# A change to a kernel

A Trainium2 kernel in Tile. Each change is traced through the code before it is run; then its result is given, and at the end why.

## The inputs

From the reference program:

~~~python
D_MODEL = 1024
BATCH = 1
SEQ = 512
DEPTH = 2
CONV_DIM = 512
CONV_WIDTH = 3
RET_HEADS = 4
RET_HEAD_DIM = 128
RET_DIM = RET_HEADS * RET_HEAD_DIM
GLA_HEADS = 4
GLA_KEY_HEAD_DIM = 64
GLA_VAL_HEAD_DIM = 128
GLA_KEY_DIM = GLA_HEADS * GLA_KEY_HEAD_DIM
GLA_VAL_DIM = GLA_HEADS * GLA_VAL_HEAD_DIM
GLA_GATE_RANK = 16
GLA_GATE_TAU = 16.0
N_BRANCHES = 3
CHUNK = 64
D_FF = (((8 * D_MODEL + 2) // 3 + 255) // 256) * 256
ROPE_BASE = 10000.0
EPS = 1e-6
IN_COLS = 3 * CONV_DIM + 4 * RET_DIM + 2 * GLA_KEY_DIM + 2 * GLA_VAL_DIM + GLA_GATE_RANK + N_BRANCHES * D_MODEL
DEPTH_2 = 1
HEAD_DIM = 64
D_MIX = D_MODEL
N_HEADS_A = (D_MIX // 2) // HEAD_DIM
N_KV_A = 2
N_HEADS_B = (D_MIX // 2) // HEAD_DIM
DILATED_CONFIGS = ((128, 1), (512, 4), (2048, 16))
Q_BLOCK = 128
GRID_W = 64
ROPE_THETA = 10000.0
D_FF_2 = 2816
NEG_INF = -1e30
A_Q = N_HEADS_A * HEAD_DIM
A_KV = N_KV_A * HEAD_DIM
B_QKV = N_HEADS_B * HEAD_DIM
QKV_COLS = A_Q + 2 * A_KV + 3 * B_QKV
def setup_inputs(seed=0):
    out = dict(first_inputs(seed))
    for name, value in second_inputs(seed + 1).items():
        if name != "x":
            out[name + "_2"] = value
    return out
def setup_inputs(seed=0):
    import zlib
    import numpy as np
    out = dict(_drawn_inputs(seed))
    spreads = {}
    factors = {'ffn1_pre_g_2': 7.795,
     'ffn1_post_g_2': 8.0,
     'mix_pre_g_2': 4.294,
     'mix_post_g_2': 21.3,
     'q_norm_g_2': 8.0,
     'k_norm_g_2': 8.0,
     'ffn2_pre_g_2': 36.863,
     'ffn2_post_g_2': 51.389}
    for name, (base, spread) in spreads.items():
        noise = np.random.default_rng([zlib.crc32(name.encode()), seed]).standard_normal(out[name].shape)
        drawn = base * np.exp(spread * noise) if base else spread * noise
        out[name] = __import__('jax').numpy.asarray(drawn.astype(out[name].dtype))
    for name, factor in factors.items():
        out[name] = (out[name] * factor).astype(out[name].dtype)
    return out
~~~

## The kernel

This version passes the check below. Parts that the changes do not touch are left out, as marked.

~~~python
from contextlib import ExitStack
import numpy as np
import concourse.bass as bass
import concourse.tile as tile
from concourse import mybir
from concourse._compat import with_exitstack
F32 = mybir.dt.float32
F32R = mybir.dt.float32r
I32 = mybir.dt.int32
AF = mybir.ActivationFunctionType
ALU = mybir.AluOpType
AX = mybir.AxisListType
# ... lines 13 to 16 left out
PHASES = ("mix0", "ffn0", "mix1", "ffn1", "f1", "att", "f2")
# ... lines 18 to 46 left out
def plan(phases):
    out = []
    for p in phases:
# ... lines 50 to 52 left out
            out += plan_mix(p)
        if p in ("ffn0", "ffn1", "f1", "f2"):
            out += plan_ffn(p)
    return out
def pack(units, mats):
    w = np.empty((len(units), 128, 1024), np.float32)
    for u, d in enumerate(units):
        m = mats[d[1]]
        if d[0] == "T":
            j = d[2]
            src = m[:, j * 128:(j + 1) * 128]
            w[u] = src.reshape(8, 128, 128).transpose(1, 0, 2).reshape(128, 1024)
        elif d[0] == "tok":
            _, _, h, k = d
            src = m[k * 128:(k + 2) * 128, h * 512:(h + 1) * 512]
            w[u] = src.reshape(2, 128, 512).transpose(1, 0, 2).reshape(128, 1024)
        elif d[0] == "pair":
            j = d[2]
            src = m[:, j * 128:(j + 2) * 128]
            w[u] = src.reshape(4, 128, 2, 128).transpose(1, 2, 0, 3).reshape(128, 1024)
    return w
class Kern:
    LA = 3
    def __init__(self, ctx, tc, phases, t):
        self.tc, self.nc, self.phases, self.t = tc, tc.nc, phases, t
        nc = self.nc
        self.units = plan(phases)
        self.u_prep = 0
        self.u_dma = 0
        self.raws = {}
        self.u_next = 0
# ... lines 84 to 94 stand in the diff
    def tmp(self, shape, dt=F32):
        return self.p_t.tile(shape, dt, name="tm", tag="t")
    def tiny(self, n=4, dt=F32):
        return self.p_m.tile([128, n], dt, name="ti", tag="m")
    def psum(self):
        return self.p_ps.tile([128, 512], F32, name="pp", tag="p")
    def setup(self):
        nc, c = self.nc, self.const
        self.x = [c.tile([128, D], F32, name=f"x{b}") for b in range(4)]
        xin = self.t["x"]
        self.eps1 = c.tile([128, 1], F32, name="eps1")
        self.one = c.tile([128, 1], F32, name="one")
        self.dum = c.tile([128, 1], F32, name="dum")
        nc.vector.memset(self.eps1, EPS)
        nc.vector.memset(self.one, 1.0)
        self.table(AF.Sqrt)
        for b in range(4):
            nc.sync.dma_start(out=self.x[b], in_=xin[b * 128:(b + 1) * 128, :])
            if b == 0:
                self.first_gain = self.gain(GAINS[self.phases[0]][0], nc.sync)
            self.load_raw((0, 1, 3, 3)[b])
        self.ht = [c.tile([128, 2, KD, 256], F32R, name=f"ht{i}") for i in range(2)]
        self.ident = c.tile([128, 128], F32, name="ident")
        nc.scalar.dma_start(out=self.ident, in_=self.t["ident"])
        self.eps4 = c.tile([128, 1], F32, name="eps4")
        nc.vector.memset(self.eps4, 4 * EPS)
        self.junk = c.tile([128, 512], F32, name="junk")
        if "att" in self.phases:
            self.bones = c.tile([128, 128], F32, name="bones")
            nc.vector.memset(self.bones, 0.0)
            for a in range(2):
                nc.vector.memset(self.bones[64 * a:64 * a + 64, 64 * a:64 * a + 64], 1.0)
            self.qkg = c.tile([128, 2], F32, name="qkg")
            nc.gpsimd.dma_start(out=self.qkg, in_=self.t["qk_gain"])
            self.rq = c.tile([128, 4, 2, 4], F32, name="rq")
# ... lines 130 to 149 stand in the diff
        return g
    def table(self, func):
        self.nc.scalar.activation(out=self.dum, in_=self.one, func=func)
    def load_raw(self, upto):
        while self.u_dma < min(upto, len(self.units)):
            r = self.p_raw.tile([128, 1024], F32, name="raw", tag="raw")
            self.nc.sync.dma_start(out=r, in_=self.t["w"][self.u_dma])
            self.raws[self.u_dma] = r
            self.u_dma += 1
    def prep(self, upto):
        nc = self.nc
        while self.u_prep < min(upto, len(self.units)):
            u = self.u_prep
            self.load_raw(u + 4)
            raw = self.raws.pop(u)
            hi = self.slot([128, 1024], F32R)
            lo = self.slot([128, 1024], F32R)
            nc.scalar.copy(out=hi, in_=raw)
            nc.vector.tensor_tensor(out=lo, in0=raw, in1=hi, op=ALU.subtract)
            self.wtiles[u] = (hi, lo)
            self.u_prep += 1
    def weight(self, want, la=None):
        u = self.u_next
        assert self.units[u][:len(want)] == want, (self.units[u], want)
        self.prep(u + 1 + (self.LA if la is None else la))
        self.u_next += 1
        return self.wtiles.pop(u)
    def tick(self, n=1):
        for _ in range(n):
            for g in list(self.bg):
                if next(g, "end") == "end":
# ... lines 181 to 184 left out
    def hT(self, i, k, half=None):
        t = self.ht[i]
        return t[:, :, k, :] if half is None else t[:, half, k, :]
# ... lines 188 to 204 left out
        ps = self.psum()
# ... lines 206 to 210 left out
        ps = self.psum()
# ... lines 212 to 217 left out
    def first_units(self, items, trans):
        ws, pss = [], []
        n = len(items)
        for half in range(2):
            for i, (want, evac) in enumerate(items):
                if half == 0:
                    ws.append(self.weight(want, la=n - 1 - i))
                    pss.append(self.psum())
# ... lines 226 to 246 left out
        ps = self.psum()
# ... lines 248 to 262 left out
        for c, ps in enumerate(pss):
# ... lines 264 to 270 left out
    def add2(self, ss):
        s1 = self.tiny(1)
        self.nc.vector.tensor_tensor(out=s1, in0=ss[:, 0:1], in1=ss[:, 1:2], op=ALU.add)
# ... lines 274 to 280 left out
    def begin(self, items):
        wpre = self.first_gain
        del self.first_gain
# ... lines 284 to 296 left out
    def out_half0(self, name, lhs, ks, f0, first, last, wpost, c, key):
        nc = self.nc
        ws = [self.weight(("tok", name, 0, k), la=max(self.LA, 4)) for k in ks[::2]]
        for b in range(4):
# ... lines 301 to 306 left out
            else:
                nc.vector.tensor_tensor(out=f, in0=ps, in1=f, op=ALU.add)
# ... lines 309 to 322 left out
    def finish(self, name, lhs, ks, f0, f1, start, wpost, c, wpre, items):
# ... lines 324 to 326 left out
        nxt = 0 if wpre is None else len(items)
# ... lines 328 to 333 left out
        def chain(b, tr):
# ... lines 335 to 337 left out
            u1 = self.tmp([128, 512])
# ... lines 339 to 342 left out
            if b and wpre is not None:
# ... lines 344 to 346 left out
            nc.vector.scalar_tensor_tensor(out=x0, in0=f0[b // 2][:, b % 2, :], scalar=r[:, 0:1], in1=x0, op0=ALU.mult, op1=ALU.add)
            if wpre is None:
                nc.sync.dma_start(out=self.t["out"][b * 128:(b + 1) * 128, 0:512], in_=x0)
            nc.vector.scalar_tensor_tensor(out=x1, in0=u1, scalar=r[:, 0:1], in1=x1, op0=ALU.mult, op1=ALU.add)
            if wpre is None:
# ... lines 352 to 375 left out
        for b in (1, 2, 3):
            if b >= 2 and wpre is not None:
# ... lines 378 to 381 left out
            else:
                mm(b, 0, nk)
            if b <= 2:
                self.prep(self.u_next + max(0, nxt - 2 + b))
            g = chain(b, tr)
            next(g, None)
        if wpre is None:
            return
        def last():
            hs[3] = self.slot([128, D])
            for c in range(2):
                self.make_h(hs[3], 3, c, r2s[3], wpre)
            self.split_h(3, self.transp(hs[3]))
        self.first_units(items, {0: lambda: next(g, None), 1: lambda: next(g, None), 2: last})
@with_exitstack
def block_kernel(ctx, tc, phases, t):
    K = Kern(ctx, tc, phases, t)
    with tc.manual_schedule():
        K.setup()
        run_phases(K)
GAINS = {"mix0": (0, 1), "ffn0": (2, 3), "mix1": (4, 5), "ffn1": (6, 7), "f1": (8, 9), "att": (10, 11), "f2": (12, 13)}
TWO_PI = 2.0 * np.pi
def parts(v, bits=12, n=3):
    out = []
    for _ in range(n - 1):
        e = np.floor(np.log2(abs(v))) if v else 0.0
        q = 2.0 ** (e - bits + 1)
        out.append(float(np.round(v / q) * q))
        v = v - out[-1]
    return out + [float(np.float32(v))]
def rotary_tables(K):
# ... lines 413 to 418 stand in the diff
    nc.gpsimd.dma_start(out=invf, in_=K.t["inv_freq"])
    ang = K.slot([128, 2, 512])
    a, t = ang[:, 0, :], ang[:, 1, :]
    w = K.slot([128, 2, 512])
    q, acc = w[:, 0, :], w[:, 1, :]
    M = 1.5 * 2.0 ** 23
    nc.vector.tensor_copy(out=a, in_=pos)
    ts(out=a, in0=a, scalar1=invf[:, 0:1], scalar2=None, op0=ALU.mult)
    yield
    def rnd(out, src, f):
        ts(out=out, in0=src, scalar1=float(f), scalar2=M, op0=ALU.mult, op1=ALU.add)
        ts(out=out, in0=out, scalar1=M, scalar2=None, op0=ALU.subtract)
    nc.vector.memset(acc, 0.0)
    for unit in (2.0 ** 20, 2.0 ** 10):
        rnd(q, a, 1.0 / unit)
        stt(out=a, in0=q, scalar=-unit, in1=a, op0=ALU.mult, op1=ALU.add)
        f = unit / TWO_PI
        c1, c2, c3 = parts(f - np.round(f))
        yield
        v = pos.bitcast(F32)
        ts(out=v, in0=q, scalar1=c1, scalar2=None, op0=ALU.mult)
        rnd(t, v, 1.0)
        nc.vector.tensor_tensor(out=v, in0=v, in1=t, op=ALU.subtract)
        yield
        stt(out=v, in0=q, scalar=c2, in1=v, op0=ALU.mult, op1=ALU.add)
        stt(out=v, in0=q, scalar=c3, in1=v, op0=ALU.mult, op1=ALU.add)
        nc.vector.tensor_tensor(out=acc, in0=acc, in1=v, op=ALU.add)
        yield
    rnd(t, acc, 1.0)
    nc.vector.tensor_tensor(out=acc, in0=acc, in1=t, op=ALU.subtract)
    def reduce(x):
        rnd(q, x, 1.0 / TWO_PI)
        for p in parts(TWO_PI):
            stt(out=x, in0=q, scalar=-p, in1=x, op0=ALU.mult, op1=ALU.add)
    reduce(a)
    yield
    stt(out=a, in0=acc, scalar=float(TWO_PI), in1=a, op0=ALU.mult, op1=ALU.add)
    reduce(a)
    yield
    ts(out=t, in0=a, scalar1=float(np.pi / 2), scalar2=None, op0=ALU.add)
    reduce(t)
    lim = 3.1415925
    for x, dst in ((t, 0), (a, 1)):
        ts(out=x, in0=x, scalar1=lim, scalar2=-lim, op0=ALU.min, op1=ALU.max)
        nc.scalar.activation(out=K.cs[:, dst, :], in_=x, func=AF.Sin)
    ts(out=K.cs[:, 1, :], in0=K.cs[:, 1, :], scalar1=invf[:, 1:2], scalar2=None, op0=ALU.mult)
class Mix:
    def __init__(self, K, tag):
        self.K, self.tag, self.l = K, tag, int(tag[3])
        self.qk = [None, None]
    def to_qk(self, which, p):
        def evac(ps):
            if self.qk[p] is None:
                self.qk[p] = self.K.slot([128, 2, 512])
            self.K.nc.scalar.activation(out=self.qk[p][:, which, :], in_=ps, func=AF.Copy, scale=0.125 if which == 0 else 1.0)
        return evac
    def items(self):
        return [(("T", self.tag + n, p), self.to_qk(w, p)) for w, n in enumerate(("gq", "gk")) for p in range(2)]
    def unit_tok(self, name, evac):
        K = self.K
        pss = [K.psum() for _ in range(4)]
        for k in range(0, 8, 2):
            w = K.weight(("tok", self.tag + name, 0, k))
            for kk in range(2):
                for b in range(4):
                    half, o = divmod(b, 2)
                    s = slice(o * 128, o * 128 + 128)
                    K.mm_tok(pss[b], (K.ht[0][:, half, k + kk, s], K.ht[1][:, half, k + kk, s]), w, kk, k + kk == 0, k + kk == 7)
            if k == 6:
                for b in range(4):
                    evac(b, pss[b])
            K.tick()
    def ga(self):
# ... lines 492 to 497 stand in the diff
        self.ga_wt = w
    def ga_mm(self):
        K, nc = self.K, self.K.nc
        ps = K.psum()
        for k in range(8):
            for i in range(2):
                nc.tensor.matmul(out=ps[0:32, :], lhsT=self.ga_wt[:, k, :], rhs=K.hT(i, k), start=k == 0 and i == 0, stop=k == 7 and i == 1)
        self.gat = K.tmp([32, 512])
        nc.scalar.copy(out=self.gat, in_=ps[0:32, :])
# ... lines 507 to 517 stand in the diff
            nc.scalar.activation(out=e, in_=e, func=AF.Exp)
            nc.scalar.activation(out=e, in_=e, func=AF.Ln, bias=K.one)
            yield
# ... lines 521 to 528 stand in the diff
        S, SO = [], [K.slot([128, 4, 256]) for _ in range(3)]
        for p in range(2):
            S.append(K.slot([128, 8, 128]))
            nc.gpsimd.memset(S[p], 0.0)
        self.S, self.SO = S, SO
        SC = 1.0 / 16.0
        for p in range(2):
            q, k, cum = self.qk[p][:, 0, :], self.qk[p][:, 1, :], cum2[:, p, :]
            QB = K.slot([128, 4, 2, 128])
            nc.gpsimd.memset(QB, 0.0)
            KO = K.slot([128, 6, 128])
            E = K.tmp([128, 512])
            tb = K.tiny(8)
            tot = cum.rearrange("p (b t) -> p b t", b=4)[:, :, 127:128]
            ts(out=tb[:, 0:4], in0=tot.rearrange("p b o -> p (b o)"), scalar1=SC, scalar2=None, op0=ALU.mult)
            nc.scalar.activation(out=E, in_=cum, func=AF.Exp, scale=SC)
            nc.scalar.activation(out=tb[:, 4:8], in_=tb[:, 0:4], func=AF.Exp)
            for h in range(2):
                r = slice(64 * h, 64 * h + 64)
                v = lambda x: x[r, 128:512].rearrange("p (b t) -> p b t", b=3)
                tt(out=QB[r, 1:4, h, :], in0=v(q), in1=v(E), op=ALU.mult)
            E2 = K.tmp([128, 512])
            for b in range(3):
                s = slice(b * 128, (b + 1) * 128)
                nc.scalar.activation(out=E2[:, s], in_=cum[:, s], func=AF.Exp, scale=-SC, bias=tb[:, b:b + 1])
            yield
            pos = {(0, 1): 0, (1, 2): 1, (2, 3): 2, (0, 2): 3, (0, 3): 4, (1, 3): 5}
            tt(out=KO[:, 0:3, :].rearrange("p b t -> p (b t)"), in0=k[:, 0:384], in1=E2[:, 0:384], op=ALU.mult)
            ts(out=KO[:, 3, :], in0=KO[:, 0, :], scalar1=tb[:, 5:6], scalar2=None, op0=ALU.mult)
            ts(out=KO[:, 4, :], in0=KO[:, 3, :], scalar1=tb[:, 6:7], scalar2=None, op0=ALU.mult)
            ts(out=KO[:, 5, :], in0=KO[:, 1, :], scalar1=tb[:, 6:7], scalar2=None, op0=ALU.mult)
# ... lines 560 to 571 left out
            for n in range(9):
                if n < 8:
                    b = 1 << max(n - 1, 0)
                    i = n % 2
                    kt = k if n == 0 else KT[:, i, :]
                    seg = lambda x: x.rearrange("p (s w t) -> p s w t", w=2, t=b)
                    if n >= 1:
                        Dt = K.tmp([128, 512])
                        c4, d4 = seg(cum), seg(Dt)
                        ns = 512 // (2 * b)
                        if n == 1:
                            tt(out=d4[:, :, 0, :], in0=c4[:, :, 1, :], in1=c4[:, :, 0, :], op=ALU.subtract)
                            nc.scalar.activation(out=d4[:, :, 0, :], in_=d4[:, :, 0, :], func=AF.Exp, scale=SC)
                            nc.scalar.copy(out=seg(kt)[:, :, 1, :], in_=seg(k)[:, :, 1, :])
                        else:
                            ref = c4[:, :, 0, b - 1:b].to_broadcast([128, ns, b])
                            tt(out=d4[:, :, 0, :], in0=ref, in1=c4[:, :, 0, :], op=ALU.subtract)
                            tt(out=d4[:, :, 1, :], in0=c4[:, :, 1, :], in1=ref, op=ALU.subtract)
                            nc.scalar.activation(out=Dt, in_=Dt, func=AF.Exp, scale=SC)
                    w = 0 if n == 0 else 1
                    for h in range(2):
                        r = slice(64 * h, 64 * h + 64)
                        o = QT[r, i, :, h, :].rearrange("p c (s t) -> p c s t", t=b)
                        x = q[r].rearrange("p (c s w t) -> p c s w t", c=4, w=2, t=b)[:, :, :, w, :]
                        if n < 2:
                            nc.scalar.copy(out=o, in_=x)
                        else:
                            y = Dt[r].rearrange("p (c s w t) -> p c s w t", c=4, w=2, t=b)[:, :, :, w, :]
                            tt(out=o, in0=x, in1=y, op=ALU.mult)
                    if n >= 1:
                        tt(out=seg(kt)[:, :, 0, :], in0=seg(k)[:, :, 0, :], in1=d4[:, :, 0, :], op=ALU.mult)
                if prev is not None:
                    pn, pkt, pi, pb, pw = prev
                    ps = K.psum()
                    for c in range(4):
# ... lines 607 to 613 stand in the diff
                yield
        self.qk = None
        self.yc = [K.slot([128, 2, 4, 128]) for _ in range(2)]
        pss, ss = [], K.tiny(16)
        for h in range(4):
            p, a = divmod(h, 2)
            ps = K.psum()
            for ib in range(4):
                for jb in range(ib + 1):
                    if jb == ib:
                        lh = S[p][:, ib * 2 + a, :]
                    else:
                        m = p * 6 + pos[(jb, ib)]
                        lh = SO[m // 4][:, m % 4, a * 128:(a + 1) * 128]
                    nc.tensor.matmul(out=ps[:, ib * 128:(ib + 1) * 128], lhsT=lh,
                                     rhs=self.gv[jb // 2][:, jb % 2, h * 128:(h + 1) * 128], start=jb == 0, stop=jb == ib)
            self.head_out(ps, self.yc, h)
            yield
        self.gv = self.S = self.SO = None
    def head_out(self, ps, y, h):
        K, nc = self.K, self.K.nc
        ss = K.tiny(4)
        for b in range(4):
            nc.scalar.activation(out=K.junk[:, 0:128], in_=ps[:, b * 128:(b + 1) * 128], func=AF.Square, accum_out=ss[:, b:b + 1])
        r = K.rstd(ss, 4, 128)
        for i in range(2):
            nc.vector.tensor_tensor(out=y[i][:, :, h, :], in0=ps[:, i * 256:(i + 1) * 256].rearrange("p (b t) -> p b t", b=2),
                                    in1=r[:, 2 * i:2 * i + 2].rearrange("p (b o) -> p b o", o=1).to_broadcast([128, 2, 128]), op=ALU.mult)
    def center_v(self, b, ps):
        K, nc = self.K, self.K.nc
        if b == 0:
# ... lines 645 to 647 left out
        nc.vector.tensor_reduce(out=m, in_=v, axis=AX.X, op=ALU.add)
        nc.vector.tensor_scalar(out=m, in0=m, scalar1=1.0 / 128, scalar2=None, op0=ALU.mult)
        nc.vector.tensor_tensor(out=self.rv[b // 2][:, b % 2, :].rearrange("p (h d) -> p h d", h=4), in0=v,
                                in1=m.rearrange("p (h o) -> p h o", o=1).to_broadcast([128, 4, 128]), op=ALU.subtract)
    def rotate(self, h, which):
        def evac(ps):
# ... lines 654 to 656 left out
            t1, t2 = K.tmp([128, 512]), K.tmp([128, 512])
            nc.vector.tensor_tensor(out=t1, in0=ps, in1=K.cs[:, 0, :], op=ALU.mult)
            for a, b in ((0, 64), (64, 0)):
                nc.vector.tensor_tensor(out=t2[a:a + 64, :], in0=ps[b:b + 64, :], in1=K.cs[a:a + 64, 1, :], op=ALU.mult)
            nc.gpsimd.tensor_tensor(out=self.rqk[h][:, which, :], in0=t1, in1=t2, op=ALU.add)
        return evac
    def retention(self):
        K, nc = self.K, self.K.nc
        mask = [K.slot([128, 2, 512]) for _ in range(2)]
        for i in range(2):
            nc.gpsimd.dma_start(out=mask[i], in_=K.t["ret_mask"][i])
        self.yb = [K.slot([128, 2, 4, 128]) for _ in range(2)]
        yield
        for h in range(4):
            mk = mask[h // 2][:, h % 2, :]
            q, k = self.rqk[h][:, 0, :], self.rqk[h][:, 1, :]
            SA, SB = K.slot([128, 1024]), K.tmp([128, 512])
            where = {0: (SA, 0), 1: (SA, 512), 2: (SB, 0), 3: (SB, 256)}
            for jb in range(4):
                n = 512 - 128 * jb
                ps = K.psum()
                nc.tensor.matmul(out=ps[:, 0:n], lhsT=k[:, jb * 128:(jb + 1) * 128], rhs=q[:, jb * 128:], start=True, stop=True)
                t, o = where[jb]
                nc.vector.tensor_tensor(out=t[:, o:o + n], in0=ps[:, 0:n], in1=mk[:, 0:n], op=ALU.mult)
            self.rqk[h] = None
            yield
            ps = K.psum()
            for ib in range(4):
                for jb in range(ib + 1):
                    t, o = where[jb]
                    c = o + (ib - jb) * 128
                    nc.tensor.matmul(out=ps[:, ib * 128:(ib + 1) * 128], lhsT=t[:, c:c + 128],
                                     rhs=self.rv[jb // 2][:, jb % 2, h * 128:(h + 1) * 128], start=jb == 0, stop=jb == ib)
            self.head_out(ps, self.yb, h)
            yield
        self.rv = None
    def conv_u(self, i):
        def evac(ps):
            self.cu = self.K.tmp([128, 512])
            self.K.nc.scalar.copy(out=self.cu, in_=ps)
        return evac
# ... lines 698 to 704 stand in the diff
            for s in (1, 2):
                nc.vector.scalar_tensor_tensor(out=y[:, s:], in0=z[:, :512 - s], scalar=w[:, 3 * i + 2 - s:3 * i + 3 - s], in1=y[:, s:],
                                               op0=ALU.mult, op1=ALU.add)
            self.cu = y
        return evac
    def conv_b(self, i):
        def evac(ps):
            K, nc = self.K, self.K.nc
            y = self.cu
            nc.vector.tensor_tensor(out=y, in0=ps, in1=y, op=ALU.mult)
            t = K.slot([128, 2, 512], F32R)
            nc.scalar.copy(out=t[:, 0, :], in_=y)
            nc.vector.tensor_tensor(out=t[:, 1, :], in0=y, in1=t[:, 0, :], op=ALU.subtract)
            self.ya.append(t)
        return evac
    def gate_out(self, name, y, gain):
        K, nc = self.K, self.K.nc
        w = K.tmp([128, 512])
        nc.gpsimd.dma_start(out=w, in_=K.t["gn"][2 * self.l + gain:2 * self.l + gain + 1, :].broadcast_to([128, 512]))
        Y = [[K.slot([128, 4, 256], F32R) for _ in range(2)] for _ in range(2)]
        def evac(b, ps):
            s = K.tmp([128, 512])
            nc.scalar.activation(out=s, in_=ps, func=AF.Sigmoid)
            nc.vector.tensor_tensor(out=s, in0=ps, in1=s, op=ALU.mult)
            nc.gpsimd.tensor_tensor(out=s, in0=s, in1=w, op=ALU.mult)
            yb = y[b // 2][:, b % 2].rearrange("p h d -> p (h d)")
            nc.vector.tensor_tensor(out=yb, in0=yb, in1=s, op=ALU.mult)
        def later():
            yield
            for b in range(4):
                ps = K.psum()
# ... lines 736 to 746 left out
        K.bg.append(g)
        return Y, g
    def gated(self, br, rhs, n):
        K, nc = self.K, self.K.nc
        width = 512 // n
        for j in range(0, 8, 2):
            sg = []
            def evac(ps):
                s = K.tmp([128, 512])
                nc.scalar.activation(out=s, in_=ps, func=AF.Sigmoid)
                sg.append(s)
# ... lines 758 to 760 left out
            if br == "a":
                self.merged.append(K.slot([128, 2, 512]))
            mg = self.merged[j // 2]
            for jj in range(2):
                ps = K.psum()
                for s in range(n):
                    o = ps[:, s * width:(s + 1) * width]
                    for k in range(4):
                        a, b = (x[:, (jj * 4 + k) * 128:(jj * 4 + k + 1) * 128] for x in (hi, lo))
                        nc.tensor.matmul(out=o, lhsT=a, rhs=rhs(0, k, s), start=k == 0, stop=False)
                        nc.tensor.matmul(out=o, lhsT=a, rhs=rhs(1, k, s), start=False, stop=False)
                        nc.tensor.matmul(out=o, lhsT=b, rhs=rhs(0, k, s), start=False, stop=k == 3)
                m = mg[:, jj, :]
                if br == "a":
                    nc.vector.tensor_tensor(out=m, in0=ps, in1=sg[jj], op=ALU.mult)
                    continue
                nc.vector.tensor_tensor(out=sg[jj], in0=ps, in1=sg[jj], op=ALU.mult)
                if br == "b":
                    nc.gpsimd.tensor_tensor(out=m, in0=m, in1=sg[jj], op=ALU.add)
                else:
                    t = K.slot([128, 2, 512], F32R)
                    nc.vector.tensor_tensor(out=m, in0=m, in1=sg[jj], op=ALU.add)
                    nc.scalar.copy(out=t[:, 0, :], in_=m)
                    nc.vector.tensor_tensor(out=t[:, 1, :], in0=m, in1=t[:, 0, :], op=ALU.subtract)
                    self.m3.append(t)
            K.tick()
    def run(self, nxt):
        K, tag = self.K, self.tag
        K.ss = {}
        self.ga()
        self.ga_mm()
        self.gv = [K.slot([128, 2, 512]) for _ in range(2)]
        gla = self.gla()
        K.bg.append(gla)
        self.unit_tok("gv", lambda b, ps: K.nc.scalar.copy(out=self.gv[b // 2][:, b % 2, :], in_=ps))
        self.ya = []
        for i in range(4):
# ... lines 798 to 808 stand in the diff
        self.merged = []
        self.gated("a", lambda i, k, s: self.ya[k][:, i, :], 1)
        self.ya = None
        K.drain(ret)
        Yb, gb = self.gate_out("rg", self.yb, 0)
        Yc, gc = self.gate_out("gr", self.yc, 1)
        K.drain(gb)
        self.gated("b", lambda i, k, s: Yb[s][i][:, k, :], 2)
        K.drain(gc)
        self.m3 = []
        wpost = K.gain(GAINS[tag][1])
        wpre = K.gain(nxt[0]) if nxt else None
        self.gated("c", lambda i, k, s: Yc[s][i][:, k, :], 2)
        del Yb, Yc
        self.merged = None
        lhs = lambda k, b: (self.m3[k][:, 0, b * 128:(b + 1) * 128], self.m3[k][:, 1, b * 128:(b + 1) * 128])
        f0 = [K.slot([128, 2, 512]) for _ in range(2)]
        ks = list(range(8))
        K.out_half0(tag + "out", lhs, ks, f0, True, True, wpost, 1, tag)
        f1 = [K.psum() for _ in range(4)]
        K.finish(tag + "out", lhs, ks, f0, f1, True, wpost, 1, wpre, nxt[1] if nxt else None)
class Att:
    SWAP = [(i + 16) % 32 for i in range(32)]
    def __init__(self, K):
        self.K, self.tag = K, "att"
        self.QS, self.ropes = {}, []
    def load(self):
        K, nc = self.K, self.K.nc
        self.tabA = K.slot([128, 2, 512])
        nc.gpsimd.dma_start(out=self.tabA, in_=K.t["rope_a"])
    def items(self):
# ... lines 840 to 857 left out
    def norm_rope(self, isk, j):
        def evac(ps):
            K, nc = self.K, self.K.nc
            sq, y = K.tmp([128, 512]), K.tmp([128, 512])
# ... lines 862 to 865 left out
            def rest():
# ... lines 867 to 884 left out
                nc.vector.tensor_tensor(out=y, in0=y, in1=sq, op=ALU.add)
                if isk:
                    self.KA = (K.slot([128, 2, 512], F32R), K.tmp([128, 512], F32R))
# ... lines 888 to 892 left out
            self.ropes.append(g)
            K.bg.append(g)
        return evac
    def keep_va(self, ps):
        K, nc = self.K, self.K.nc
        v = K.tmp([128, 512])
# ... lines 899 to 907 left out
        self.ropes.append(g)
        K.bg.append(g)
    def split_v(self, ps, dst):
        v = ps.rearrange("p (g d) -> p g d", d=64)
        self.K.nc.scalar.copy(out=dst[:, :, 0:64], in_=v)
        self.K.nc.vector.tensor_tensor(out=dst[:, :, 64:128], in0=v, in1=dst[:, :, 0:64], op=ALU.subtract)
    def rope_b(self, isk, j):
        def evac(ps):
            K, nc = self.K, self.K.nc
            t1, t2 = K.tmp([128, 512]), K.tmp([128, 512])
# ... lines 918 to 920 left out
            nc.gpsimd.tensor_tensor(out=t1, in0=t1, in1=t2, op=ALU.add)
# ... lines 922 to 934 left out
            self.ropes.append(g)
            K.bg.append(g)
        return evac
    def qk(self, st):
        K, nc = self.K, self.K.nc
# ... lines 940 to 942 left out
        for i in range(2):
# ... lines 944 to 947 left out
            st["s"].append(ps)
    def softmax(self, st):
        K, nc = self.K, self.K.nc
        P = st["p"] = K.slot([128, 2, 512])
        m = K.tiny(8)
        for i, ps in enumerate(st["s"]):
            if st["mask"] is None:
                nc.vector.tensor_reduce(out=m[:, i:i + 1], in_=ps, axis=AX.X, op=ALU.max)
            else:
                o = 384 - 128 * (2 * st["half"] + i)
                nc.vector.tensor_tensor_reduce(out=P[:, i, :], in0=ps, in1=st["mask"][:, o:o + 512], scale=1.0, scalar=-3e38,
                                               op0=ALU.add, op1=ALU.max, accum_out=m[:, i:i + 1])
        if st["mask"] is None:
# ... lines 961 to 963 left out
        for i, ps in enumerate(st["s"]):
            src, sc = (ps, st["r"][:, i:i + 1]) if st["mask"] is None else (P[:, i, :], 0.125)
            nc.scalar.activation(out=P[:, i, :], in_=src, func=AF.Exp, scale=sc, bias=m[:, 2 + i:3 + i], accum_out=m[:, 4 + i:5 + i])
        st["m"] = m
        del st["s"]
# ... lines 969 to 973 left out
    def turn(self, st):
        K, nc = self.K, self.K.nc
# ... lines 976 to 979 left out
        for i in range(2):
# ... lines 981 to 983 left out
            st["tr"].append(ps)
    def turn_hi(self, st):
        for i, ps in enumerate(st["tr"]):
# ... lines 987 to 989 left out
        for i, ps in enumerate(st.pop("tr")):
# ... lines 991 to 993 left out
        K, nc = self.K, self.K.nc
# ... lines 995 to 1001 left out
    def pv_out(self, st):
        if st["half"] == 0:
            return
        K, nc = self.K, self.K.nc
        a = st["a"]
        r, o = slice(64 * a, 64 * a + 64), slice(64 - 64 * a, 128 - 64 * a)
        if a == 0:
            self.y = K.tmp([128, 512])
        y = self.y
        nc.scalar.copy(out=y[r, :], in_=self.O[o, :])
        nc.vector.tensor_tensor(out=y[r, :], in0=self.O[r, :], in1=y[r, :], op=ALU.add)
# ... lines 1013 to 1018 left out
        K = self.K
# ... lines 1020 to 1049 left out
    def run(self, nxt):
        K, nc = self.K, self.K.nc
        K.ss = {}
        K.LA = 2
# ... lines 1054 to 1072 left out
        A, B = [], []
        for t in range(4):
            for a in range(2):
                for half in range(2):
                    def late_a(t=t, a=a, half=half):
                        r = dict(q=self.QS[t], kh=self.KA[0][:, a, :], kl=self.KA[1], r=K.rq[:, t, a, 2 * half:2 * half + 2])
                        if a and half:
                            self.QS.pop(t)
                        return r
                    A.append(dict(late=late_a, a=a, half=half, mask=None, k=t, v=lambda jb, a=a: self.VA[:, jb * 2 + a, :]))
                    def late_b(t=t, a=a, half=half):
                        while t not in self.QB or t not in self.KB:
                            if next(fill, "end") == "end":
                                K.tick()
                        r = dict(q=self.QB[t], kh=self.KB[t][0][:, a, :], kl=self.KB[t][1])
                        if a and half:
                            self.QB.pop(t)
                            self.KB.pop(t)
                        return r
                    B.append(dict(late=late_b, a=a, half=half, mask=0, k=4 + t, v=lambda jb, h=2 * t + a: VB[jb][:, h, :]))
        fill = units((0, 1))
        self.steps(A, fill, lambda i: 1)
        for _ in fill:
            pass
        self.KA = self.VA = None
        mask = K.slot([128, 896])
        nc.gpsimd.dma_start(out=mask, in_=K.t["dil_mask"])
        for st in B:
            st["mask"] = mask
        lhs = lambda k, b: (self.heads[k][:, 0, b * 128:(b + 1) * 128], self.heads[k][:, 1, b * 128:(b + 1) * 128])
        f0 = [None, None]
# ... lines 1104 to 1109 stand in the diff
        fill = fill_b()
        self.steps(B, fill, lambda i: 1 + (i >= 16))
        for _ in fill:
            pass
        VB[:] = [None] * 4
        mask = None
        wpost = K.gain(GAINS["att"][1])
        wpre = K.gain(nxt[0]) if nxt else None
        K.LA = 3
        K.out_half0("attout", lhs, (4, 5, 6, 7), f0, False, True, wpost, 1, "att")
        f1 = [K.psum() for _ in range(4)]
        K.finish("attout", lhs, list(range(8)), f0, f1, True, wpost, 1, wpre, nxt[1] if nxt else None)
class Ffn:
    def __init__(self, K, tag):
        self.K, self.tag = K, tag
        self.p = {}
        self.sil = {}
    def gate(self, j):
        def evac(ps):
            s = self.K.tmp([128, 512])
            self.K.nc.scalar.activation(out=s, in_=ps, func=AF.Silu)
            self.sil[j] = s
        return evac
    def up(self, j):
        def evac(ps):
            K, nc = self.K, self.K.nc
            s = self.sil.pop(j)
            nc.vector.tensor_tensor(out=s, in0=ps, in1=s, op=ALU.mult)
            p = K.slot([128, 2, 512], F32R)
            nc.scalar.copy(out=p[:, 0, :], in_=s)
            nc.vector.tensor_tensor(out=p[:, 1, :], in0=s, in1=p[:, 0, :], op=ALU.subtract)
# ... lines 1141 to 1148 left out
    def run(self, nxt):
        K, tag = self.K, self.tag
# ... lines 1151 to 1154 left out
        for ci, n in enumerate(FF_CHUNKS):
# ... lines 1156 to 1168 left out
            else:
# ... lines 1170 to 1177 left out
                for k in ks:
                    del self.p[k]
            j0 += n
def run_phases(K):
    K.ss = {}
    objs = []
    for p in K.phases:
        objs.append(Mix(K, p) if p.startswith("mix") else Att(K) if p == "att" else Ffn(K, p))
    if any(p.startswith("mix") for p in K.phases):
        K.bg.append(rotary_tables(K))
    K.begin(objs[0].items())
    for i, o in enumerate(objs):
        nxt = (GAINS[K.phases[i + 1]][0], objs[i + 1].items()) if i + 1 < len(objs) else None
# ... lines 1191 to 1193 left out
def host_layout(inp, phases):
# ... lines 1195 to 1224 left out
    out = {"x": a["x"][0], "w": pack(plan(phases), mats), "gains": gains, "ident": np.eye(128, dtype=np.float32)}
    if any(p.startswith("mix") for p in phases):
        out.update(mix_layout(a, mats))
    if "att" in phases:
        out.update(att_layout(a))
    return out
def att_layout(a):
# ... lines 1232 to 1247 left out
    mask = np.where(cnt > 0, 8.0 * np.log(np.maximum(cnt, 1)), -1e30).astype(np.float32)
    gain = np.stack([np.tile(a["q_norm_g_2"][0], 2), np.tile(a["k_norm_g_2"][0], 2)], 1)
    return {"rope_a": two(ra), "rope_b": two(rb), "dil_mask": mask, "qk_gain": gain}
B_ORDER = np.concatenate([np.arange(0, 16), np.arange(32, 48), np.arange(16, 32), np.arange(48, 64)])
def mix_layout(a, mats):
# ... lines 1253 to 1261 left out
    mask = np.zeros((128, 8, 64), np.int32)
    for n in range(8):
# ... lines 1264 to 1266 left out
        if n == 0:
            mask[:, n] = j == i
        elif n == 1:
            mask[:, n] = (j == i) | (j == i - 1)
        else:
            mask[:, n] = (j // (2 * b) == i // (2 * b)) & (j % (2 * b) < b)
# ... lines 1273 to 1277 left out
    return {"mix_small": small, "ga_w": ga, "gn": gn, "a2": a["gla_w_a2"], "positions": a["positions"].reshape(1, 512),
            "inv_freq": np.stack([inv, sign], 1).astype(np.float32), "gla_mask": mask, "ret_mask": ret}
def build(arrays, phases):
# ... lines 1281 to 1284 left out
    with tile.TileContext(nc) as tc:
        block_kernel(tc, phases, t)
# ... lines 1287 to 1293 left out
~~~

## The check

Each version is built for the chip and then run in the instruction-level simulator with its race detector on. The run must end, and the outputs must be finite and agree with the reference within bounds. A version can fail by a data race, a semaphore race, a deadlock, NaN or inf, wrong values, a read of memory that it has not written, or a refusal by the build. The simulator fills memory that was never written with NaN and refuses most reads of bytes that still belong to an earlier tile. Tile gives a tile its slot at its first write; tiles of one tag take their slots in the order in which the code first writes them, while other ready work may be reordered; a deadlock over slots is found when the kernel is built.

## Change 1, to the kernel above

~~~diff
--- before.py
+++ after.py
@@ -84,11 +84,13 @@
         self.wtiles = {}
         pool = lambda name, bufs, **kw: ctx.enter_context(tc.tile_pool(name=name, bufs=bufs, **kw))
         self.const = pool("const", 1)
-        self.p_s = pool("s", 29)
+        self.p_s = pool("s", 31)
         self.p_t = pool("t", 8)
         self.p_raw = pool("raw", 3)
         self.p_m = pool("m", 16)
         self.p_ps = pool("ps", 8, space=bass.MemoryType.PSUM)
+        self.dram = pool("dram", 1, space=bass.MemoryType.DRAM)
+        self.cs = self.cs_dram = None
         self.bg = []
     def slot(self, shape, dt=F32):
         return self.p_s.tile(shape, dt, name="sl", tag="s")
@@ -130,20 +132,8 @@
             self.eps64 = c.tile([128, 1], F32, name="eps64")
             nc.vector.memset(self.eps64, 64 * EPS)
         if any(p.startswith("mix") for p in self.phases):
-            self.ones = c.tile([128, 128], F32, name="ones")
-            nc.vector.memset(self.ones, 1.0)
-            self.gmask = c.tile([128, 8, 64], I32, name="gmask")
-            nc.gpsimd.dma_start(out=self.gmask, in_=self.t["gla_mask"])
-            self.mixc, self.ga_w, self.a2 = [], [], []
-            for l in range(2):
-                m = c.tile([128, 16], F32, name=f"mixc{l}")
-                nc.gpsimd.dma_start(out=m, in_=self.t["mix_small"][l])
-                self.mixc.append(m)
-                a2 = c.tile([32, 256], F32, name=f"a2{l}")
-                for i in range(2):
-                    nc.gpsimd.dma_start(out=a2[16 * i:16 * i + 16, :], in_=self.t["a2"][l])
-                self.a2.append(a2)
-            self.cs = c.tile([128, 2, 512], F32, name="cs")
+            self.mixc = c.tile([128, 2, 16], F32, name="mixc")
+            nc.gpsimd.dma_start(out=self.mixc, in_=self.t["mix_small"].rearrange("l p c -> p l c"))
     def gain(self, i, queue=None):
         g = self.slot([128, D])
         (queue or self.nc.gpsimd).dma_start(out=g, in_=self.t["gains"][i:i + 1, :].broadcast_to([128, D]))
@@ -413,6 +403,7 @@
     nc = K.nc
     ts = nc.vector.tensor_scalar
     stt = nc.vector.scalar_tensor_tensor
+    K.cs = K.slot([128, 2, 512])
     pos = K.slot([128, 512], I32)
     nc.gpsimd.dma_start(out=pos, in_=K.t["positions"].broadcast_to([128, 512]))
     invf = K.tiny(2)
@@ -492,6 +483,9 @@
         K, nc = self.K, self.K.nc
         raw = K.tmp([128, 8, 16])
         nc.gpsimd.dma_start(out=raw, in_=K.t["ga_w"][self.l])
+        self.a2 = K.tmp([32, 256])
+        for i in range(2):
+            nc.gpsimd.dma_start(out=self.a2[16 * i:16 * i + 16, :], in_=K.t["a2"][self.l])
         w = K.tmp([128, 8, 32], F32R)
         nc.vector.tensor_copy(out=w[:, :, 0:16], in_=raw)
         nc.vector.tensor_tensor(out=w[:, :, 16:32], in0=raw, in1=w[:, :, 0:16], op=ALU.subtract)
@@ -507,11 +501,13 @@
     def gla(self):
         K, nc = self.K, self.K.nc
         tt, ts, stt = nc.vector.tensor_tensor, nc.vector.tensor_scalar, nc.vector.scalar_tensor_tensor
-        ba = K.mixc[self.l][:, 12:14]
+        ones = K.tmp([128, 128])
+        nc.gpsimd.memset(ones, 1.0)
+        ba = K.mixc[:, self.l, 12:14]
         cum2 = K.slot([128, 2, 512])
         for p in range(2):
             ps = K.psum()
-            nc.tensor.matmul(out=ps, lhsT=K.a2[self.l][:, p * 128:(p + 1) * 128], rhs=self.gat, start=True, stop=True)
+            nc.tensor.matmul(out=ps, lhsT=self.a2[:, p * 128:(p + 1) * 128], rhs=self.gat, start=True, stop=True)
             z, e = K.tmp([128, 512]), K.tmp([128, 512])
             nc.scalar.activation(out=z, in_=ps, func=AF.Identity, bias=ba[:, p:p + 1])
             stt(out=e, in0=z, scalar=-1.0, in1=z, op0=ALU.mult, op1=ALU.min)
@@ -521,8 +517,11 @@
             stt(out=z, in0=z, scalar=0.0, in1=e, op0=ALU.min, op1=ALU.subtract)
             for b in range(4):
                 s = slice(b * 128, (b + 1) * 128)
-                nc.vector.tensor_tensor_scan(cum2[:, p, s], K.ones, z[:, s], 0.0, op0=ALU.mult, op1=ALU.add)
+                nc.vector.tensor_tensor_scan(cum2[:, p, s], ones, z[:, s], 0.0, op0=ALU.mult, op1=ALU.add)
             yield
+        del ones
+        gmask = K.tmp([128, 8, 64], I32)
+        nc.gpsimd.dma_start(out=gmask, in_=K.t["gla_mask"])
         KT, QT = K.slot([128, 2, 512]), K.slot([128, 2, 4, 2, 64])
         nc.gpsimd.memset(KT, 0.0)
         nc.gpsimd.memset(QT, 0.0)
@@ -607,7 +606,7 @@
                         nc.tensor.matmul(out=ps[:, c * 128:(c + 1) * 128], lhsT=pkt[:, c * 128:(c + 1) * 128],
                                          rhs=QT[:, pi, c].rearrange("p h t -> p (h t)"), start=True, stop=True)
                     dst = S[p].rearrange("p g (s w t) -> p g s w t", w=2, t=pb)[:, :, :, pw, :]
-                    mask = K.gmask[:, pn, :].rearrange("p (g s t) -> p g s t", g=1, t=pb).to_broadcast([128, 8, 64 // pb, pb])
+                    mask = gmask[:, pn, :].rearrange("p (g s t) -> p g s t", g=1, t=pb).to_broadcast([128, 8, 64 // pb, pb])
                     nc.vector.copy_predicated(dst, mask, ps.rearrange("p (g s t) -> p g s t", g=8, t=pb))
                 if n < 8:
                     prev = (n, kt, i, b, w)
@@ -698,7 +697,7 @@
     def conv_c(self, i):
         def evac(ps):
             K, nc = self.K, self.K.nc
-            w = K.mixc[self.l]
+            w = K.mixc[:, self.l, :]
             z, y = self.cu, K.tmp([128, 512])
             nc.vector.tensor_tensor(out=z, in0=ps, in1=z, op=ALU.mult)
             nc.vector.tensor_scalar(out=y, in0=z, scalar1=w[:, 3 * i + 2:3 * i + 3], scalar2=None, op0=ALU.mult)
@@ -798,11 +797,18 @@
             K.unit_T(("T", tag + "cu", i), self.conv_u(i))
             K.unit_T(("T", tag + "cc", i), self.conv_c(i))
             K.unit_T(("T", tag + "cb", i), self.conv_b(i))
+        if K.cs is None:
+            K.cs = K.slot([128, 2, 512])
+            K.nc.gpsimd.dma_start(out=K.cs, in_=K.cs_dram)
         self.unit_tok("rv", self.center_v)
         self.rqk = [None] * 4
         for h in range(4):
             K.unit_T(("T", tag + "rq", h), self.rotate(h, 0))
             K.unit_T(("T", tag + "rk", h), self.rotate(h, 1))
+        if K.cs_dram is None and tag == "mix0" and "mix1" in K.phases:
+            K.cs_dram = K.dram.tile([128, 2, 512], F32, name="cs_dram")
+            K.nc.gpsimd.dma_start(out=K.cs_dram, in_=K.cs)
+        K.cs = None
         K.drain(gla)
         ret = self.retention()
         K.bg.append(ret)
@@ -1104,6 +1110,7 @@
         def fill_b():
             yield from units((2, 3))
             self.tabB = None
+            K.LA = 3
             for i in range(2):
                 f0[i] = K.slot([128, 2, 512])
             yield from K.half0_gen("attout", lhs, (0, 1, 2, 3), f0)
~~~

### Trace

1. The diff in order, with no judgement yet.
- Pool `s` goes from 29 to 31 slots of 4 KiB. A DRAM pool with one buffer is added. `K.cs` and `K.cs_dram` start as None.
- `setup` loses `ones`, `gmask`, two `a2`, two `mixc` and `cs`. One `mixc` [128,2,16] replaces the pair, loaded by a rearranged DMA.
- `rotary_tables` takes `K.cs` from tag `s`.
- `ga` takes `self.a2` [32,256] from tag `t` and fills it with two DMAs.
- `gla` takes `ones` and `gmask` from tag `t`. The bias, the matmul operand, the scan and the mask read the new names.
- `conv_c` slices `K.mixc[:, self.l, :]`.
- `Mix.run` reloads `cs` from DRAM before `rv` when it is None, and after the rotates saves it (mix0 only) and drops it.
- `fill_b` sets `K.LA = 3` before the half-0 projection.

2. Space. Pool `s` adds 2·4096 = 8192 bytes per partition. The constants lose ones 512, gmask 2048, a2 2·1024, mixc 2·64 and cs 4096, which is 8832. The new `mixc` adds 128. Net: 8192 + 128 − 8832 = −512. The passing version is x 16384, ht 32768, s 118784, t 16384, raw 12288, m 1024, ident 512, junk 2048, bones 512, rq 128 and the 8832 above: 209664 and a few tiny tiles. That is within 5 KiB of the roughly 208 KiB (212992) that the Trainium skill's SBUF page gives as usable. The new total is about 209152, and the shapes of `t` tiles stay at most 2048 bytes (`gmask` is 8·64·4 = 2048). It fits with more room than before.

3. `mixc`. Does the new load put the same values in place? The old code read `mix_small[l]` into [128,16], so the source is [2,128,16]. "l p c -> p l c" gives [128,2,16], with partition as dim 0 on the SBUF side and contiguous 64-byte runs on both sides. `K.mixc[:, self.l, 12:14]` is [128,2], and `ba[:, p:p + 1]` remains a per-partition bias. `w[:, 3 * i + 2:3 * i + 3]` in `conv_c` picks the same columns. `rearrange` on a `t` entry is plausible, as `K.t["positions"].broadcast_to` is already called directly on one.

4. `a2`. Who writes it before the matmul? `ga` issues both DMAs, rows 0–15 and 16–31, from `K.t["a2"][self.l]`. `run` calls `self.ga()` before the `gla` generator can take a step. All 32 rows are written, and `self.gat` is [32,512] from partition 0, so the contraction matches. Mix1 has its own object, so its `l` is 1.

5. `ones` and `gmask`. `nc.gpsimd.memset(ones, 1.0)` writes SBUF, which GpSimd may do, and precedes the scans; the scan's SBUF inputs `ones` and `z` both start at partition 0. `gmask` is filled by DMA with all [128,8,64] ints after the scans and is read at `gmask[:, pn, :]`. The scheduler's tracked dependencies order DMA against VectorE. No nested function captures `ones`, and `del ones` is legal Python.

6. Can tag `t`, with 8 slots, deadlock now? Does a tile's life end with the last Python reference or the last access? In the passing code `ga_wt`, `gat`, generator locals `z`, `e`, `E`, `E2`, `Dt`, then `cu` and conv's `y` would be nine by reference, over 8. So life must end at the last access. Counting in program order:
- `ga`: raw, a2, w = 3. After `ga_mm`: a2, gat = 2.
- gla p=0 and p=1: a2, gat, ones, z, e = 5. These take four steps, and `unit_tok` for gv ticks four times with no `t` tile in its evacuation. Even overlapped with conv's `cu` and `y` it is 7.
- p loop at n=1: gmask, E is finished after QB, Dt, perhaps E2: at most 4, plus two conv or two rotate tiles = 6.
- n=8: gmask and two rotate tiles = 3.
- After `K.drain(gla)` `gmask` is finished; retention's SB and gated's `sg` meet no new tile.
The peak stays at or under 8 in an order that the code itself gives, so a slot can always be freed by earlier work. The GpSimd queue, which carries the memset and the new DMAs, follows that same order.

7. Tag `s` in the mixes. `K.cs` is first written at `nc.scalar.activation(out=K.cs[:, dst, :]...)` in the last step of the rotary generator, so it takes its slot there. It adds one live slot until after `rk` 3. In mix1 the reload adds one over the `rv`, `rq`, `rk` stretch. Both are one against two extra slots.

8. `cs` names. At the `if K.cs is None` test in mix0, has the generator started? It is put in `K.bg` before `K.begin`, and `unit_tok` for gv calls `K.tick()` four times; the first step sets `K.cs`. The test is then false, so the None `cs_dram` is not used as a source. Does the table finish before `rotate`? It needs about ten steps; four come from gv and others from `unit_T`, whose ticks are left out. The diff does not remove ticks, and `rotate` reads `K.cs` when its evacuation runs, as before.

9. The DRAM round trip. The save, `out=K.cs_dram, in_=K.cs`, comes after both halves were written (`dst` 0 and 1, then the in-place sign multiply). It precedes `K.cs = None`, which only drops a name. In mix1 `in_=K.cs_dram` reads it. The Trainium skill's DMA page warns that two DMAs on one queue are not ordered; here both ends are tiles of a pool, and the tile history puts a completion wait between write and read. The reload writes all [128,2,512] before the first rotate. Mix1 does not enter the save branch, since `tag == "mix0"` fails. dtype and shape match, so no cast.

10. `K.LA = 3` in `fill_b`. `weight` preps one more unit ahead, thus one extra hi and lo: two `s` slots. The old peak was within 29, so the new one is within 31, and `cs` is not alive in attention. `load_raw(u + 4)` keeps its distance from the prepped unit, so the raw pool sees the same pattern. The unit order in `plan` is unchanged, so the assertion in `weight` sees the same names. Values do not depend on how early a weight is split.

11. Omitted lines. Whether any of them still names `K.ones`, `K.gmask` or `K.a2` cannot be seen; every printed use was changed. `self.ga_w` was an empty list with no printed reader.

12. Weighing. The arithmetic is the same, space shrinks by 512 bytes, tag `t` peaks near 7 of 8, and tag `s` growth is matched by its two slots. The riskiest new access is mix1's read of `cs_dram`, closed by the save `K.nc.gpsimd.dma_start(out=K.cs_dram, in_=K.cs)` on a tracked tile. The remaining doubt is a slot deadlock through unseen tiles. The forecast is that the version passes.

Verdict before the run: it passes the check (chance of passing: 84 in 100).

### Result

The version passed the check.

## Why change 1 passed

A near version deadlocked:

~~~text
DeadlockException: Deadlock detected!
Tile sl_17432 (needed by I-17461, InstTensorCopy from kernel.py::987) is waiting for a slot of tag 's' of pool 's' (bufs=29); all of that tag's slots are held by sl_16073, sl_16076, sl_16079, sl_16082, sl_16378, sl_16591, sl_16803, sl_16938, sl_16941, sl_17233, sl_17275, sl_17276, sl_17283, sl_17284, sl_17320, sl_17325, sl_17326, sl_17362, sl_17378, sl_17389, sl_17392, sl_17396, sl_17397, sl_17402, sl_17403, sl_17408, sl_17409, sl_17414, sl_17415.
[cut]
~~~

From that version to this one (the hunks that bear on the fault; 7 others are left out):

~~~diff
--- before.py
+++ after.py
@@ -85,9 +85,11 @@
         pool = lambda name, bufs, **kw: ctx.enter_context(tc.tile_pool(name=name, bufs=bufs, **kw))
         self.const = pool("const", 1)
-        self.p_s = pool("s", 29)
+        self.p_s = pool("s", 31)
         self.p_t = pool("t", 8)
         self.p_raw = pool("raw", 3)
         self.p_m = pool("m", 16)
         self.p_ps = pool("ps", 8, space=bass.MemoryType.PSUM)
+        self.dram = pool("dram", 1, space=bass.MemoryType.DRAM)
+        self.cs = self.cs_dram = None
         self.bg = []
     def slot(self, shape, dt=F32):
@@ -131,18 +133,6 @@
             nc.vector.memset(self.eps64, 64 * EPS)
         if any(p.startswith("mix") for p in self.phases):
-            self.ones = c.tile([128, 128], F32, name="ones")
-            nc.vector.memset(self.ones, 1.0)
-            self.gmask = c.tile([128, 8, 64], I32, name="gmask")
-            nc.gpsimd.dma_start(out=self.gmask, in_=self.t["gla_mask"])
-            self.mixc, self.ga_w, self.a2 = [], [], []
-            for l in range(2):
-                m = c.tile([128, 16], F32, name=f"mixc{l}")
-                nc.gpsimd.dma_start(out=m, in_=self.t["mix_small"][l])
-                self.mixc.append(m)
-                a2 = c.tile([32, 256], F32, name=f"a2{l}")
-                for i in range(2):
-                    nc.gpsimd.dma_start(out=a2[16 * i:16 * i + 16, :], in_=self.t["a2"][l])
-                self.a2.append(a2)
-            self.cs = c.tile([128, 2, 512], F32, name="cs")
+            self.mixc = c.tile([128, 2, 16], F32, name="mixc")
+            nc.gpsimd.dma_start(out=self.mixc, in_=self.t["mix_small"].rearrange("l p c -> p l c"))
     def gain(self, i, queue=None):
         g = self.slot([128, D])
@@ -804,4 +806,8 @@
             K.unit_T(("T", tag + "rq", h), self.rotate(h, 0))
             K.unit_T(("T", tag + "rk", h), self.rotate(h, 1))
+        if K.cs_dram is None and tag == "mix0" and "mix1" in K.phases:
+            K.cs_dram = K.dram.tile([128, 2, 512], F32, name="cs_dram")
+            K.nc.gpsimd.dma_start(out=K.cs_dram, in_=K.cs)
+        K.cs = None
         K.drain(gla)
         ret = self.retention()
@@ -1105,5 +1111,5 @@
             yield from units((2, 3))
             self.tabB = None
-            K.LA = 4
+            K.LA = 3
             for i in range(2):
                 f0[i] = K.slot([128, 2, 512])
~~~

The place most likely to break is tag `s` during the B heads. There, `fill_b` projects half 0 while the attention steps still hold their own slots.

`weight` calls `self.prep(u + 1 + (self.LA if la is None else la))`, and each prepared unit holds a `hi` and a `lo`. `K.LA = 2` allows 3 pairs from unit `u` on, or 6 slots. `K.LA = 3` allows 4 such pairs, or 8. The near version's `K.LA = 4` allows 5 such pairs, or 10.

The near version thus asked for four slots more than the passing kernel from the same 29. Its message lists 29 held `s` tiles and a waiting `InstTensorCopy`, whose line is left out. It does not say which held tiles are weights; the adjacent ids at the end of the list are likely `hi`/`lo` pairs.

This version adds two slots of demand and two buffers, `pool("s", 31)`. If the kernel with `K.LA = 2` fits in 29, the extra pair fits in 31. LA 3 with 29 buffers, and LA 4 with 31, were not run.

The removed constants pay for the buffers: 8192 + 128 − 8832 = −512 bytes. `cs`, now in tag `s`, has its last access before attention.

The deciding rule, from the message and the task's statement on slots, is that a tile waits at its first write until a slot of its tag is free.

On a chip. No chip run of this version is shown, and a pass in the simulator leaves that open.

The trace in hindsight. The forecast was right. Step 10 decided it: one more prepared unit is two `s` slots, met by two more buffers; step 2 showed that they fit. Recounted: 209664 before, 209152 after, ten rotary steps, nine `t` tiles by reference. 

Step 12 ranked the `cs_dram` read as riskiest, while the near run points to the slot budget of step 10.

Steps 6 to 8 rested partly on left-out lines: the ticks of `unit_T`, the tiles of `center_v`, and an unformed base count for tag `s` in the mixes. The pass settles those slot doubts, the unseen uses of `K.ones` or `K.gmask`, and the legality of `rearrange` on `mix_small`, for the build and simulator only.

To carry over. When a change raises a weight lookahead inside a section that shares its slot tag with other live tiles, count two slots per extra unit here and compare that with the buffers added. Then check in bytes what pays for those buffers.
